# A change to a kernel

A Trainium2 kernel in Tile. Each change is traced through the code before it is run; then its result is given, and at the end why.

## The inputs

From the reference program:

~~~python
D_MODEL = 1024
BATCH = 1
SEQ = 512
DEPTH = 1
HEAD_DIM = 64
D_MIX = D_MODEL
A_HEADS = D_MIX // 2 // HEAD_DIM
A_KV = A_HEADS // 4
B_HEADS = D_MIX // 2 // HEAD_DIM
B_KV = B_HEADS // 4
D_A = A_HEADS * HEAD_DIM
D_B = B_HEADS * HEAD_DIM
KV_A = A_KV * HEAD_DIM
KV_B = B_KV * HEAD_DIM
N_HEADS_TOTAL = A_HEADS + B_HEADS
SWA_WINDOW = 128
ATTN_BLOCK = 128
CMP_LEN = 32
CMP_STRIDE = 16
CMP_HIDDEN = 256
SEL_LEN = 64
SEL_TOPK = 16
NSA_WINDOW = 512
NSA_Q_CHUNK = 32
N_NSA_BRANCHES = 3
N_BUCKETS = 32
MAX_DISTANCE = 128
FORCE_BONUS = 1e4
EPS = 1e-6
PROJ_SIZES = (D_A, KV_A, KV_A, D_A,
              D_B, KV_B, KV_B, KV_B, KV_B, KV_B, KV_B, D_B, B_HEADS * N_NSA_BRANCHES)
D_PROJ = sum(PROJ_SIZES)
kernel_name = "hybrid_swa_sink_nsa_adaln_block"
_drawn_inputs = setup_inputs
def setup_inputs(seed: int = 0) -> dict:
    key = jax.random.key(seed)
    ks = jax.random.split(key, 24)
    nrm = lambda k, shape, s: jax.random.normal(k, shape, jnp.float32) * s
    gain = lambda k, shape: 1.0 + 0.1 * jax.random.normal(k, shape, jnp.float32)
    L = DEPTH
    return {
        "x": nrm(ks[0], (BATCH, SEQ, D_MODEL), 1.0),
        "c": nrm(ks[1], (BATCH, D_MODEL), 1.0),
        "w_ada": nrm(ks[2], (L, D_MODEL, 3 * D_MODEL), 0.5 * D_MODEL ** -0.5),
        "b_ada": nrm(ks[3], (L, 3 * D_MODEL), 0.01),
        "norm_gain": gain(ks[4], (L, D_MODEL)),
        "w_in": nrm(ks[5], (L, D_MODEL, D_PROJ), D_MODEL ** -0.5),
        "b_nsa_gate": nrm(ks[6], (L, B_HEADS * N_NSA_BRANCHES), 0.1),
        "q_gain_a": gain(ks[7], (L, HEAD_DIM)),
        "k_gain_a": gain(ks[8], (L, HEAD_DIM)),
        "sinks": nrm(ks[9], (L, A_HEADS), 1.0),
        "q_gain_b": gain(ks[10], (L, HEAD_DIM)),
        "k_gain_cmp": gain(ks[11], (L, HEAD_DIM)),
        "k_gain_sel": gain(ks[12], (L, HEAD_DIM)),
        "k_gain_win": gain(ks[13], (L, HEAD_DIM)),
        "cmp_pos_k": nrm(ks[14], (L, CMP_LEN, HEAD_DIM), 0.5),
        "cmp_pos_v": nrm(ks[15], (L, CMP_LEN, HEAD_DIM), 0.5),
        "w_cmp_k1": nrm(ks[16], (L, CMP_LEN * HEAD_DIM, CMP_HIDDEN), (CMP_LEN * HEAD_DIM) ** -0.5),
        "w_cmp_k2": nrm(ks[17], (L, CMP_HIDDEN, HEAD_DIM), CMP_HIDDEN ** -0.5),
        "w_cmp_v1": nrm(ks[18], (L, CMP_LEN * HEAD_DIM, CMP_HIDDEN), (CMP_LEN * HEAD_DIM) ** -0.5),
        "w_cmp_v2": nrm(ks[19], (L, CMP_HIDDEN, HEAD_DIM), CMP_HIDDEN ** -0.5),
        "w_out": nrm(ks[20], (L, D_MIX, D_MODEL), D_MIX ** -0.5),
        "rel_bias": nrm(ks[21], (N_BUCKETS, N_HEADS_TOTAL), 0.5),
    }
def setup_inputs(seed=0):
    import zlib
    import numpy as np
    out = dict(_drawn_inputs(seed))
    spreads = {}
    factors = {'b_ada': 8.0,
     'norm_gain': 5.675,
     'b_nsa_gate': 8.0,
     'q_gain_a': 8.0,
     'k_gain_a': 8.0,
     'sinks': 40.15,
     'q_gain_b': 8.0,
     'k_gain_cmp': 8.0,
     'k_gain_sel': 8.0,
     'k_gain_win': 8.0,
     'cmp_pos_k': 8.0,
     'cmp_pos_v': 2.705,
     'w_cmp_k1': 5.355,
     'w_cmp_k2': 5.53,
     'rel_bias': 3.987}
    for name, (base, spread) in spreads.items():
        noise = np.random.default_rng([zlib.crc32(name.encode()), seed]).standard_normal(out[name].shape)
        drawn = base * np.exp(spread * noise) if base else spread * noise
        out[name] = __import__('jax').numpy.asarray(drawn.astype(out[name].dtype))
    for name, factor in factors.items():
        out[name] = (out[name] * factor).astype(out[name].dtype)
    return out
~~~

## The kernel

This version passes the check below. Parts that the changes do not touch are left out, as marked.

~~~python
from contextlib import ExitStack, contextmanager
import numpy as np
import concourse.bass as bass
import concourse.tile as tile
from concourse import mybir
from concourse._compat import with_exitstack
F32 = mybir.dt.float32
F32R = mybir.dt.float32r
I32 = mybir.dt.int32
BF16 = mybir.dt.bfloat16
AF = mybir.ActivationFunctionType
OP = mybir.AluOpType
AX = mybir.AxisListType
PSUM = bass.MemoryType.PSUM
DRAM = bass.MemoryType.DRAM
S, D, HD, NB = 512, 1024, 64, 4
EPS = 1e-6
BIG = 1e30
MAGIC = 0x5F3759DF
BUCKET_STARTS = [0, 1, 2, 3, 4, 5, 6, 7, 8, 9, 10, 11, 12, 13, 14, 15, 16, 19, 21, 24, 27, 31, 35, 40,
                 46, 52, 59, 67, 77, 87, 99, 113]
LINE = 640
GW = 280
AHEAD = 4
N1, N2 = 3, 9
ND = 20
NR = 4
LW = 5
MODPE = (1,)
MC = (1, 2, 1, 1, 1, 1, 1, 1)
WL_DVE = (0, 1, 2)
def rev(ap):
    dims = [list(e) for e in ap.ap]
    step, n = dims[-1]
    dims[-1] = [-step, n]
    return bass.AP(tensor=ap.tensor, offset=ap.offset + step * (n - 1), ap=dims)
class Stream:
    def __init__(self, gen):
        self.gen, self.done, self.debt = gen, False, 0.0
    def adv(self, us):
        self.debt += us
        while not self.done and self.debt > 0:
            try:
                self.debt -= next(self.gen)
            except StopIteration:
                self.done = True
    def drain(self):
        self.adv(1e9)
@contextmanager
def in_order(tc):
    traced = tc.nc.cur_bb.bb.instructions
    n = len(traced)
    yield
    info = mybir.DependencyInfo(mybir.DependencyClass.NoSync, mybir.DependencyReason.DATA)
    last = {}
    for i in tc.nc.cur_bb.bb.instructions[n:]:
        if i.engine in last:
            tc.add_manual_dep(i, last[i.engine].name, info, reason="in_order")
        last[i.engine] = i
@with_exitstack
def hybrid_layer_kernel(ctx, tc, A, out):
    nc = tc.nc
    PE, DVE, ACT, POOL, SP = nc.tensor, nc.vector, nc.scalar, nc.gpsimd, nc.sync
    dram = ctx.enter_context(tc.tile_pool(name="dram", bufs=1, space=DRAM))
    con = ctx.enter_context(tc.tile_pool(name="con", bufs=1))
    t2 = ctx.enter_context(tc.tile_pool(name="t2", bufs=33))
    rawp = ctx.enter_context(tc.tile_pool(name="rawp", bufs=5))
    pw = ctx.enter_context(tc.tile_pool(name="pw", bufs=4))
    sm = ctx.enter_context(tc.tile_pool(name="sm", bufs=2))
    def T2(dt, name):
        return t2.tile([128, S], dt, name=name, tag="t2")
    def rsqrt(v, n):
        yi = sm.tile([128, n], I32, name="n_yi")
        hv = sm.tile([128, n], F32, name="n_hv")
        p = sm.tile([128, n], F32, name="n_p")
        t = sm.tile([128, n], F32, name="n_t")
        y = sm.tile([128, n], F32, name="n_y")
        DVE.tensor_scalar(yi, v.bitcast(I32), 1, None, op0=OP.arith_shift_right)
        DVE.tensor_scalar(yi, yi, -1.0, float(MAGIC), op0=OP.mult, op1=OP.add)
        DVE.tensor_scalar(hv, v, -0.5, None, op0=OP.mult)
        cur = yi.bitcast(F32)
        DVE.tensor_tensor(p, hv, cur, op=OP.mult)
        for n in range(3):
            DVE.tensor_tensor(t, p, cur, op=OP.mult)
            DVE.scalar_tensor_tensor(y, t, 1.5, cur, op0=OP.add, op1=OP.mult)
            if n < 2:
                DVE.scalar_tensor_tensor(p, t, 1.5, p, op0=OP.add, op1=OP.mult)
            cur = y
        return y
    first = con.tile([128, 168], F32, name="first")
    cT, prm, ident = first[:, 0:8], first[:, 8:40], first[:, 40:168]
    rest = con.tile([128, 960], F32, name="rest")
    sml, anti = rest[:, 0:416], rest[:, 416:544]
    pos = rest[:, 544:576].rearrange("p (a b) -> p a b", a=2)
    w2 = rest[:, 576:832].rearrange("p (a b d) -> p a b d", a=2, b=2)
    cmask = rest[:, 832:960].rearrange("p (a b) -> p a b", a=NB)
    qga, kga, qgb, kgs, kgw, kgc = (sml[:, 64 * i:64 * i + 64] for i in range(6))
    bnsa, sinks = sml[:, 384:408], sml[:, 408:416]
    ident_r = con.tile([128, 128], F32R, name="ident_r")
    ones = con.tile([128, 1], F32, name="ones")
# ... lines 101 to 103 left out
    gacc = con.tile([128, D], F32, name="gacc")
    line_d = dram.tile([2, 8, LINE], F32, name="line_d")
    kg = con.tile([128, 4, HD], F32, name="kg")
    nsink = con.tile([128, 8], F32, name="nsink")
    sc_col = con.tile([128, 8], F32, name="sc_col")
    prm1 = con.tile([128, 8], F32, name="prm1")
    va = con.tile([128, NB, 128], F32, name="va")
    vs = con.tile([128, NB, 128], F32, name="vs")
    vw = con.tile([128, NB, 128], F32, name="vw")
    gsig = con.tile([128, NB, 24], F32, name="gsig")
    grev = con.tile([128, NB, 24], F32, name="grev")
# ... lines 115 to 120 left out
    def load_next():
        if pending:
            g, h = pending.pop(0)
            n = A["w_" + g].shape[3]
            t = rawp.tile([128, 4, GW], F32, name="raw")
            SP.dma_start(t[:, :, 0:n], A["w_" + g][h])
            raws[g, h] = t[:, :, 0:n]
    COL = ("kv_cmp", "z_a0", "z_a1", "z_b0", "z_b1", "o0", "o1", "o2", "o3")
# ... lines 129 to 132 left out
    def split(g, p):
        if g in COL:
            src = raws[g, p % 2][:, :, 128 * (p // 2):128 * (p // 2) + 128]
        else:
            src = raws[g, p // 2][:, 2 * (p % 2):2 * (p % 2) + 2, :]
        sh = [src.shape[1], src.shape[2]]
        view = lambda t: t[:, 0:sh[0] * sh[1]].rearrange("p (k n) -> p k n", k=sh[0])
        wh = view(pw.tile([128, 2 * GW], F32R, name="wh"))
        wl = view(pw.tile([128, 2 * GW], F32R, name="wl"))
        ACT.activation(wh, src, AF.Copy)
        (DVE if p in WL_DVE else POOL).tensor_tensor(wl, src, wh.bitcast(F32), op=OP.subtract)
        pieces[g, p] = (wh, wl)
        if p == 3 or (p == (2 if g in COL else 1)):
            load_next()
    def split_to(g, p, ahead):
        while split_done[0] < min(len(split_list), split_pos[g, p] + ahead + 1):
            n, q = split_list[split_done[0]]
            if not all((n, h) in raws for h in ((0, 1) if n in COL else (q // 2,))):
                break
            split(n, q)
            split_done[0] += 1
    st = ExitStack()
    stp = st.enter_context(tc.tile_pool(name="stp", bufs=1))
    ps_pj = ctx.enter_context(tc.tile_pool(name="ps_pj", bufs=2, space=PSUM))
    spb = st.enter_context(tc.tile_pool(name="spb", bufs=1, space=PSUM))
    xT = [stp.tile([128, S], F32, name=f"xT{k}") for k in range(8)]
    ada, wst = {}, {}
    ada_ring = stp.tile([128, NR, 8, 2, 128], F32, name="ada_ring")
    wst_ring = stp.tile([128, NR, 768], F32, name="wst_ring")
    def load_ada(k):
        ada[k] = ada_ring[:, k % NR]
        for e in range(2):
            SP.dma_start(ada[k][:, 4 * e:4 * e + 4], A["w_ada_ss"][k][:, 4 * e:4 * e + 4])
    def load_wst(k):
        wst[k] = wst_ring[:, k % NR]
        SP.dma_start(wst[k], A["w_qkv_a"][k])
    scz = con.tile([128, 8, 32], F32, name="scz")
    macc = {}
    def mod_dve(k):
        accs = [stp.tile([128, 2, 128], F32, name=f"macc{e}", bufs=2) for e in range(2)]
        macc[k] = accs[0]
        a = ada[k]
        for j in range(8):
            acc = accs[j % 2]
            if j < 2:
                DVE.tensor_scalar(acc, a[:, j], sc_col[:, j:j + 1], None, op0=OP.mult)
            else:
                DVE.scalar_tensor_tensor(acc, a[:, j], sc_col[:, j:j + 1], acc, op0=OP.mult, op1=OP.add)
            yield
        DVE.tensor_tensor(accs[0], accs[0], accs[1], op=OP.add)
    def mod_pe(k):
        pm = ps_pj.tile([128, 512], F32, name="pj")[:, 0:256]
        for j in range(8):
            c = j % 4
            if j == 4:
                yield
            PE.matmul(pm[32 * c:32 * c + 32, :], scz[:, j, :], ada[k][:, j].rearrange("p a b -> p (a b)"),
                      start=j < 4, stop=j >= 4, skip_group_check=True)
        macc[k] = stp.tile([128, 2, 128], F32, name="macc0", bufs=2)
        ACT.activation(macc[k].rearrange("p a b -> p (a b)"), pm, AF.Copy)
    pj_q = [spb.tile([128, 512], F32, name=f"sq{tb}") for tb in range(4)]
    pj_kv = [spb.tile([128, 2, 256], F32, name=f"skv{p}") for p in range(2)]
    bl = []
    lsb = {}
    def bias_line(a, b, bank):
        if b == 0:
            lsb[a] = rawp.tile([128, 4, GW], F32, name="raw").rearrange("p a b -> p (a b)")[0:8, 0:LINE]
        pl = bank[0:8, 0:320]
        PE.matmul(pl, bl[a][:, LINE:LINE + 8], bl[a][:, 320 * b:320 * b + 320], start=True, stop=True)
        yield
        ACT.activation(lsb[a][:, 320 * b:320 * b + 320], pl, AF.Copy)
    AB = con.tile([128, 8, 2], F32, name="AB")
    hf, y, ws = {}, {}, {}
    def mod_col(k):
        pc = ps_pj.tile([128, 512], F32, name="pj")
        for s in range(2):
            PE.matmul(pc[:, s:s + 1], macc[k][:, s, :], ones, start=True, stop=True)
        DVE.tensor_tensor(AB[:, k, 1:2], pc[:, 0:1], prm[:, k:k + 1], op=OP.add)
        DVE.scalar_tensor_tensor(AB[:, k, 0:1], pc[:, 1:2], prm1[:, k:k + 1], prm[:, 24 + k:25 + k],
                                 op0=OP.add, op1=OP.mult)
    def weights(k):
        wh = stp.tile([128, 768], F32R, name="swh", bufs=2)
        wl = stp.tile([128, 768], F32R, name="swl", bufs=2)
        ACT.activation(wh, wst[k], AF.Copy)
        POOL.tensor_tensor(wl, wst[k], wh.bitcast(F32), op=OP.subtract)
        ws[k] = wh, wl
    def scaled(k, eng, by, parts=(slice(0, S),)):
        y[k] = stp.tile([128, S], F32, name="y", bufs=3)
        for c in parts:
            eng.tensor_tensor(y[k][:, c], xT[k][:, c], by[:, c], op=OP.mult)
    def h_high(k, parts=(slice(0, S),)):
        hf[k] = T2(F32, "hf")
        for t in (hh[k], hf[k]):
            for c in parts:
                ACT.activation(t[:, c], y[k][:, c], AF.Identity, bias=AB[:, k, 1:2], scale=AB[:, k, 0:1])
    def h_low(k):
        DVE.tensor_tensor(hl[k], hf[k], hh[k].bitcast(F32), op=OP.subtract)
    def first_proj(k, n):
        h, w = ((hh[k], ws[k][0]), (hh[k], ws[k][1]), (hl[k], ws[k][0]))[n]
        f, l = k == 0 and n == 0, k == 7 and n == 2
        for tb in range(NB):
            lt = h[:, tb * 128:(tb + 1) * 128]
            PE.matmul(pj_q[tb], lt, w[:, 0:512], start=f, stop=l, skip_group_check=True)
            PE.matmul(pj_kv[tb // 2][:, tb % 2, :], lt, w[:, 512:768], start=f and tb % 2 == 0, stop=l,
                      skip_group_check=True)
    with in_order(tc):
        zero = con.tile([128, 512], BF16, name="zero")
# ... lines 240 to 242 left out
        for a in range(2):
            bl.append(rawp.tile([128, 4, GW], F32, name="raw").rearrange("p a b -> p (a b)")[:, 0:LINE + 8])
# ... lines 245 to 259 left out
        sacc = stp.tile([128, S], F32, name="sacc")
# ... lines 261 to 267 left out
        th = con.tile([128, 8], F32, name="th")
        ACT.activation(th, cT, AF.Tanh, scale=0.5)
        DVE.scalar_tensor_tensor(sc_col, th, 1.0, cT, op0=OP.add, op1=OP.mult)
        DVE.tensor_scalar(sc_col, sc_col, 0.5, None, op0=OP.mult)
# ... lines 272 to 278 left out
        pr = ps_pj.tile([128, 512], F32, name="pj")
        for tb in range(NB):
            PE.matmul(pr[:, tb:tb + 1], sacc[:, tb * 128:(tb + 1) * 128], ones, start=True, stop=True)
        sx = con.tile([128, NB], F32, name="sx")
# ... lines 283 to 291 left out
        rbp = ps_pj.tile([128, 512], F32, name="pj")
# ... lines 293 to 299 left out
        rb = stp.tile([128, S], F32, name="rb")
# ... lines 301 to 305 left out
        def mod_steps(k, n):
            if k < 8 and k not in MODPE:
                g = mods.setdefault(k, mod_dve(k))
                for _ in range(n):
                    next(g, None)
        mod_steps(1, 9)
        h_low(0)
        for k in range(8):
# ... lines 314 to 319 left out
            def nxt():
                if k == 7:
                    return
                if k == 0:
                    next(pm1, None)
                weights(k + 1)
                mod_steps(k + 1, 9)
# ... lines 327 to 333 left out
                if k < 6:
                    scaled(k + 2, POOL, rb)
            for p in range(3):
                if p == MC[k]:
                    nxt()
                if p == 2 and k >= 6:
                    split_to("kv_cmp", 2 * (k - 6) + 1, 0)
                if (k, p) != (0, 1):
# ... lines 342 to 345 left out
        DVE.tensor_tensor(kg[:, 3], qgb, kgc, op=OP.mult)
        DVE.tensor_scalar(kg[:, 0:3], kg[:, 0:3], -(HD ** -0.5), None, op0=OP.mult)
        DVE.tensor_scalar(kg[:, 3], kg[:, 3], HD ** -0.5, None, op0=OP.mult)
        DVE.tensor_scalar(nsink, sinks, -1.0, None, op0=OP.mult)
    qraw = [T2(F32, f"qraw{tb}") for tb in range(NB)]
    qsq = [T2(F32, f"qsq{tb}") for tb in range(NB)]
    kraw = T2(F32, "kraw").rearrange("p (a b d) -> p a b d", a=2, b=2)
    for tb in range(NB):
        ACT.activation(qsq[tb], pj_q[tb], AF.Square)
        if tb % 2:
            p = tb // 2
            DVE.tensor_copy(kraw[:, p], pj_kv[p][:, :, 0:128])
            ACT.activation(va[:, 2 * p:2 * p + 2, :], pj_kv[p][:, :, 128:256], AF.Copy)
    for tb in range(NB):
        if tb % 2:
            DVE.tensor_copy(qraw[tb], pj_q[tb])
        else:
            ACT.activation(qraw[tb], pj_q[tb], AF.Copy)
    st.close()
    mp = ctx.enter_context(tc.tile_pool(name="mp", bufs=1))
    ps_px = ctx.enter_context(tc.tile_pool(name="ps_px", bufs=1, space=PSUM))
    ps_t = ctx.enter_context(tc.tile_pool(name="ps_t", bufs=2, space=PSUM))
    ps_s = ctx.enter_context(tc.tile_pool(name="ps_s", bufs=2, space=PSUM))
    ps_o = ctx.enter_context(tc.tile_pool(name="ps_o", bufs=1, space=PSUM))
    def W2(name, shape=(128, 512)):
        return mp.tile(list(shape), F32, name=name, tag="w2", bufs=5)
    def PT():
        return ps_t.tile([128, 512], F32, name="pt")
    n_pj = [0]
    def PJ():
        n_pj[0] += 1
        return (ps_px if n_pj[0] % 3 == 0 else ps_pj).tile([128, 512], F32, name="pj")
    def unit_nat(g, tbs, n, bank):
        cost = 3 * max(n, 256) * 0.000425
        for t, tb in enumerate(tbs):
            for k in range(8):
                split_to(g, k // 2, AHEAD)
                wh, wl = pieces[g, k // 2]
                for m, (h, w) in enumerate(((hh[k], wh), (hh[k], wl), (hl[k], wh))):
                    PE.matmul(bank[:, t * n:(t + 1) * n], h[:, tb * 128:(tb + 1) * 128], w[:, k % 2, :],
                              start=k == 0 and m == 0, stop=k == 7 and m == 2)
                yield cost
    def unit_col(g, ch, bank, src=(hh, hl)):
        for k in range(8):
            split_to(g, 2 * ch + k // 4, AHEAD)
            wh, wl = (x[:, k % 4, :] for x in pieces[g, 2 * ch + k // 4])
            for m, (w, h) in enumerate(((wh, src[0][k]), (wh, src[1][k]), (wl, src[0][k]))):
                PE.matmul(bank, w, h, start=k == 0 and m == 0, stop=k == 7 and m == 2)
            yield 0.65
    qs = {}
    kT = {}
    for ty in range(3):
        for g in range(2):
            kT[ty, g] = mp.tile([128, 2, S], F32R, name=f"kT{ty}{g}")
    def sumsq(dst, src, nblk, on_act):
        sq = W2("sq")[:, 0:nblk * HD]
        if on_act:
            ACT.activation(sq.rearrange("p (a b) -> p a b", a=src.shape[1]) if len(src.shape) == 3 else sq,
                           src, AF.Square)
        else:
            POOL.tensor_tensor(sq, src, src, op=OP.mult)
        DVE.tensor_reduce(dst, sq.rearrange("p (b d) -> p b d", d=HD), AX.X, OP.add)
    def rnorm(ssq, n):
        DVE.tensor_scalar(ssq, ssq, 1.0 / HD, EPS, op0=OP.mult, op1=OP.add)
        return rsqrt(ssq, n)
    def q_scale(src, rn, blocks):
        qn = W2("qn", (128, 8, HD))
        DVE.tensor_tensor(qn, src.rearrange("p (b d) -> p b d", d=HD), rn[:, :, None].to_broadcast([128, 8, HD]),
                          op=OP.mult)
        qc = mp.tile([128, 8, 2, HD], F32R, name="qc", tag="qc", bufs=2)
        ACT.activation(qc[:, :, 0, :], qn, AF.Copy)
        DVE.tensor_tensor(qc[:, :, 1, :], qn, qc[:, :, 0, :].bitcast(F32), op=OP.subtract)
        yield 0.0
        for half in range(2):
            pt = PT()
            for b in range(4):
                PE.transpose(pt[:, b * 128:(b + 1) * 128].bitcast(F32R),
                             qc[:, 4 * half + b].rearrange("p a d -> p (a d)"), ident_r)
            for b in range(4):
                h, tb = blocks[4 * half + b]
                if h not in qs:
                    qs[h] = T2(F32R, f"qs{h}")
                dst = qs[h][:, tb * 128:(tb + 1) * 128]
                src_ = rev(pt[:, b * 128:(b + 1) * 128])
                if b % 2:
                    DVE.tensor_copy(dst, src_)
                else:
                    ACT.activation(dst, src_, AF.Copy)
            yield 0.44
    def k_scale(ty, p, src, rn):
        kn = W2("kn", (128, 4, HD))
        for t in range(2):
            DVE.tensor_tensor(kn[:, 2 * t:2 * t + 2], src[:, t].rearrange("p (g d) -> p g d", d=HD),
                              rn[:, 2 * t:2 * t + 2, None].to_broadcast([128, 2, HD]), op=OP.mult)
        DVE.tensor_tensor(kn, kn, kg[:, ty:ty + 1, :].to_broadcast([128, 4, HD]), op=OP.mult)
        kc = mp.tile([128, 2, 4, HD], F32R, name="kc", tag="qc", bufs=2)
        ACT.activation(kc[:, 0], kn, AF.Copy)
        DVE.tensor_tensor(kc[:, 1], kn, kc[:, 0].bitcast(F32), op=OP.subtract)
        yield 0.0
        pt = PT()
        for hl_ in range(2):
            for t in range(2):
                PE.transpose(pt[:, (2 * hl_ + t) * 128:(2 * hl_ + t + 1) * 128].bitcast(F32R),
                             kc[:, hl_, 2 * t:2 * t + 2].rearrange("p g d -> p (g d)"), ident_r)
        for g in range(2):
            src_ = pt[64 * g:64 * g + 64, :].rearrange("p (a t) -> p a t", a=2)
            ACT.activation(kT[ty, g][0:64, :, 256 * p:256 * p + 256], src_, AF.Copy)
            DVE.tensor_copy(kT[ty, g][64:128, :, 256 * p:256 * p + 256], src_)
        yield 0.44
    def prep_a():
        ss = sm.tile([128, 40], F32, name="ss_a")
        for tb in range(NB):
            DVE.tensor_reduce(ss[:, 8 * tb:8 * tb + 8], qsq[tb].rearrange("p (b d) -> p b d", d=HD), AX.X, OP.add)
        sumsq(ss[:, 32:40], kraw.rearrange("p a b d -> p (a b d)"), 8, True)
        rn = rnorm(ss, 40)
        yield 0.0
        for p in range(2):
            yield from k_scale(0, p, kraw[:, p], rn[:, 32 + 4 * p:36 + 4 * p])
        for tb in range(NB):
            yield from q_scale(qraw[tb], rn[:, 8 * tb:8 * tb + 8], [(h, tb) for h in range(8)])
    X, vc, PTc = {}, {}, {}
    def cmp_x(kv, bank):
        tt = T2(F32, "cmpt").rearrange("p (g u) -> p g u", g=2)
        for g in range(2):
            for par in range(2):
                src = bank[64 * g:64 * g + 64, par:512:2]
                dst = tt[64 * par:64 * par + 64, g, :]
                if g:
                    DVE.tensor_copy(dst, src)
                else:
                    ACT.activation(dst, src, AF.Copy)
        x = mp.tile([128, 16, 2, 32], F32, name="pp", bufs=3)
        POOL.memset(x[:, :, :, 31:32], 0.0)
        base = tt[:, :, 0:1]
        part = [list(e) for e in base.ap][0]
# ... lines 481 to 484 left out
    def cmp_mlp():
        ph = ps_s.tile([128, 512], F32, name="s")
        for q in range(4):
            for i in range(4):
                ii = 4 * q + i
                for kv in range(2):
                    PE.matmul(ph[64 * kv:64 * kv + 64, 0:256], X[kv][:, ii].rearrange("p g n -> p (g n)"),
                              raws[f"cmp{kv}", q][:, i, :], start=ii == 0, stop=ii == 15, skip_group_check=True)
            yield 1.9
            load_next()
            load_next()
        th_ = W2("cth", (128, 256))
        ACT.activation(th_, ph[:, 0:256], AF.Tanh, scale=0.5)
        sh = W2("csh", (128, 256))
        DVE.scalar_tensor_tensor(sh, th_, 1.0, ph[:, 0:256], op0=OP.add, op1=OP.mult)
        yield 0.0
        pt = PT()
        for hc in range(2):
            PE.transpose(pt[:, 128 * hc:128 * hc + 128], sh[:, 128 * hc:128 * hc + 128], ident)
        sT = W2("csT", (128, 2, 64))
        sTv = W2("csTv", (128, 2, 2, 4, 32))
        ptv = pt[:, 0:256].rearrange("p (c n) -> p c n", c=2)
        ACT.activation(sT, ptv[:, :, 0:64], AF.Copy, scale=0.5)
        for hc in range(2):
            DVE.tensor_scalar(sTv[:, hc], ptv[:, hc, 64:128].rearrange("p (g n) -> p g n", g=2)[:, :, None, :]
                              .to_broadcast([128, 2, 4, 32]), 0.5, None, op0=OP.mult)
        yield 0.25
        po = ps_s.tile([128, 512], F32, name="s")
        for hc in range(2):
            PE.matmul(po[0:64, 0:64], sT[:, hc, :], w2[:, 0, hc, :], start=hc == 0, stop=hc == 1)
        pv = ps_s.tile([128, 512], F32, name="s")
        for g in range(2):
            for hc in range(2):
                PE.matmul(pv[:, 64 * g:64 * g + 64], sTv[:, hc, g].rearrange("p r n -> p (r n)"), w2[:, 1, hc, :],
                          start=hc == 0, stop=hc == 1)
        for g in range(2):
            vc[g] = mp.tile([128, HD], F32, name=f"vc{g}")
            ACT.activation(vc[g], pv[:, 64 * g:64 * g + 64], AF.Copy)
        kcn = mp.tile([64, 2, HD], F32, name="kcn")
        sq = mp.tile([64, HD], F32, name="kcsq")
        ssk = sm.tile([128, 1], F32, name="ssk")
        DVE.memset(ssk, 1.0)
        ACT.activation(sq, po[0:64, 0:64], AF.Square, accum_out=ssk[0:64, :])
        rn = rnorm(ssk, 1)
        DVE.scalar_tensor_tensor(kcn, po[0:64, None, 0:64].to_broadcast([64, 2, HD]), rn[0:64, :],
                                 kg[0:64, 3:4, :].to_broadcast([64, 2, HD]), op0=OP.mult, op1=OP.mult)
        yield 1.3
        pt = PT()
        PE.transpose(pt[:, 0:64], kcn.rearrange("p a d -> p (a d)"), ident[0:64, 0:64])
        kTc = mp.tile([128, 2, 32], F32, name="kTc")
        DVE.tensor_copy(kTc.rearrange("p g n -> p (g n)"), pt[:, 0:64])
        yield 0.1
        X["kTc"] = kTc
    def cmp_attn():
        kTc = X["kTc"]
        L = [mp.tile([128, 2, 2, 128], F32, name="pa", bufs=3) for _ in range(2)]
        for g in range(2):
            ps = ps_s.tile([128, 512], F32, name="s")
            for r in range(4):
                PE.matmul(ps[32 * r:32 * r + 32, :], kTc[:, g, :], qs[8 + 4 * g + r].bitcast(F32),
                          start=True, stop=True)
            st_ = W2("cst")
            ACT.activation(st_.rearrange("p (i q) -> p i q", i=NB), rev(ps.rearrange("p (i q) -> p i q", i=NB)), AF.Copy)
            yield 0.95
            pt = PT()
            for i in range(NB):
                PE.transpose(pt[:, 128 * i:128 * i + 128], st_[:, 128 * i:128 * i + 128], ident)
            for i in range(NB):
                DVE.tensor_tensor(L[i // 2][:, i % 2, g].rearrange("p (r n) -> p r n", r=4),
                                  pt[:, 128 * i:128 * i + 128].rearrange("p (r n) -> p r n", r=4),
                                  cmask[:, i:i + 1, :].to_broadcast([128, 4, 32]), op=OP.add)
            yield 0.44
        for e in range(2):
            Lv = L[e].rearrange("p i g (r n) -> p (i g r) n", n=32)
            m = sm.tile([128, 16], F32, name="cm")
            DVE.tensor_reduce(m, Lv, AX.X, OP.max)
            DVE.tensor_scalar(m, m, -1e25, None, op0=OP.max)
            DVE.tensor_tensor(Lv, Lv, m[:, :, None].to_broadcast([128, 16, 32]), op=OP.subtract)
            ACT.activation(Lv, Lv, AF.Exp)
            dn = sm.tile([128, 16], F32, name="cd")
            DVE.tensor_reduce(dn, Lv, AX.X, OP.add)
            DVE.tensor_scalar(dn, dn, 1e-30, None, op0=OP.max)
            DVE.reciprocal(dn, dn)
            DVE.tensor_tensor(dn.rearrange("p (i h) -> p i h", i=2), dn.rearrange("p (i h) -> p i h", i=2),
                              gsig[:, 2 * e:2 * e + 2].rearrange("p i (h c) -> p i h c", c=3)[:, :, :, 0], op=OP.mult)
            POOL.tensor_tensor(Lv, Lv, dn[:, :, None].to_broadcast([128, 16, 32]), op=OP.mult)
        yield 0.0
        for g in range(2):
            pt = PT()
            for i in range(NB):
                PE.transpose(pt[:, 128 * i:128 * i + 128], L[i // 2][:, i % 2, g, :], ident)
            PTc[g] = T2(F32, f"ptc{g}")
            ACT.activation(PTc[g], pt, AF.Copy)
            yield 0.44
    def gate_slice(q):
        g = gacc[:, 256 * q:256 * q + 256]
        for j in range(8):
            a = raws[f"gate{q}", j // 4][:, j % 4]
            if j == 0:
                POOL.tensor_scalar(g, a, sc_col[:, 0:1], None, op0=OP.mult)
            else:
                t = mp.tile([128, 256], F32, name="gt", bufs=4)
                POOL.tensor_scalar(t, a, sc_col[:, j:j + 1], None, op0=OP.mult)
                POOL.tensor_tensor(g, g, t, op=OP.add)
            if j % 4 == 3:
                load_next()
            yield 0.0
    posts = []
    def with_posts(gen):
        for cost in gen:
            if posts:
                c = next(posts[0], None)
                if c is None:
                    posts.pop(0)
                else:
                    cost += c
            yield cost
    def flush_posts():
        while posts:
            yield from posts.pop(0)
    def post_kv_sel(p, bv):
        ACT.activation(vs[:, 2 * p:2 * p + 2, :], bv[:, :, 128:256], AF.Copy)
        ss = sm.tile([128, 4], F32, name="ss_k")
        sumsq(ss, bv[:, :, 0:128], 4, True)
        rn = rnorm(ss, 4)
        yield from k_scale(1, p, bv[:, :, 0:128], rn)
    def post_kv_win(p, kr):
        ss = sm.tile([128, 4], F32, name="ss_k")
        sumsq(ss, kr, 4, True)
        rn = rnorm(ss, 4)
        yield from k_scale(2, p, kr, rn)
    def post_gate():
        gs = gsig.rearrange("p a b -> p (a b)")
        ACT.activation(gs, gs, AF.Tanh, scale=0.5)
        DVE.tensor_scalar(gs, gs, 0.5, 0.5, op0=OP.mult, op1=OP.add)
        pt = PT()
        PE.matmul(pt[:, 0:96], anti, gs, start=True, stop=True)
        DVE.tensor_copy(grev.rearrange("p a b -> p (a b)"), pt[:, 0:96])
        yield 0.2
    def post_q(b, half, p):
        ss = sm.tile([128, 8], F32, name="ss_q")
        sumsq(ss, b, 8, True)
        rn = rnorm(ss, 8)
        yield from q_scale(b, rn, [(8 + 4 * half + h, 2 * p + t) for t in range(2) for h in range(4)])
    def gen1():
# ... lines 630 to 638 left out
        for p in range(2):
            kr = W2("kr", (128, 2, 128))
            for t in range(2):
                tb = 2 * p + t
                b = PJ()
                yield from with_posts(unit_nat("kv_win_g", (tb,), GW, b))
                ACT.activation(vw[:, tb, :], b[:, 128:256], AF.Copy)
                DVE.tensor_tensor(gsig[:, tb, :], b[:, 256:280], bnsa, op=OP.add)
                DVE.tensor_copy(kr[:, t, :], b[:, 0:128])
            posts.insert(0, post_kv_win(p, kr))
# ... lines 649 to 657 left out
    def post_z(n, b):
        t = W2("zth")
        ACT.activation(t, b, AF.Tanh, scale=0.5)
        z = W2("sza") if n < 4 else T2(F32, "szb")
        DVE.scalar_tensor_tensor(z, t, 1.0, b, op0=OP.add, op1=OP.mult)
        yield 0.0
        if n < 4:
            make_y(n, o_a[n], z)
        else:
            sz[n - 4] = z
    yh, yl = {}, {}
    def make_y(c, o, z):
        yf = W2("yf")
        DVE.scalar_tensor_tensor(yf, o, 0.5, z, op0=OP.mult, op1=OP.mult)
        yh[c], yl[c] = T2(F32R, f"yh{c}"), T2(F32R, f"yl{c}")
        ACT.activation(yh[c], yf, AF.Copy)
        DVE.tensor_tensor(yl[c], yf, yh[c].bitcast(F32), op=OP.subtract)
    def gen2():
        posts.append(cmp_attn())
        for q in range(4):
            posts.append(gate_slice(q))
        for n in range(8):
            b = PJ()
            yield from with_posts(unit_col(f"z_{'ab'[n // 4]}{n % 4 // 2}", n % 2, b))
            posts.insert(0, post_z(n, b))
        yield from flush_posts()
    bias = {}
    def load_bias_a(r):
        t = mp.tile([128, 2, 256], F32, name="bias", bufs=4)
        for g in range(2):
            src = line_d[0, 4 * g + r:4 * g + r + 1, :]
            SP.dma_start(t[:, g, :], bass.AP(tensor=src.tensor, offset=src.offset + 256, ap=[[1, 128], [1, 256]]))
        bias["a", r] = t
    def load_bias_b(r):
        for g in range(2):
            t = mp.tile([128, 512], F32, name="bias", bufs=4)
            src = line_d[1, 4 * g + r:4 * g + r + 1, :]
            SP.dma_start(t, bass.AP(tensor=src.tensor, offset=src.offset, ap=[[1, 128], [1, 512]]))
            bias["b", r, g] = t
    def slot_scores(sl):
        kind, r, br, i = sl["id"]
        lo = max(0, i - 1) * 128 if kind == "a" else 0
        w = (i + 1) * 128 - lo
        P = mp.tile([128, 2, 256], F32, name="pa", bufs=3) if kind == "a" else mp.tile([128, 2, 512], F32, name="pp", bufs=3)
        nm = sm.tile([128, 2], F32, name="nm", bufs=4)
        dn = sm.tile([128, 2], F32, name="dn", bufs=4)
        ps_a = ps_s.tile([128, 512], F32, name="s") if kind == "a" else None
        for g in range(2):
            h = (0 if kind == "a" else 8) + 4 * g + r
            ps = ps_a[:, 256 * g:256 * g + w] if kind == "a" else ps_s.tile([128, 512], F32, name="s")[:, 0:w]
            k = kT[br, g]
            for hl_ in range(2):
                PE.matmul(ps, qs[h][:, 128 * i:128 * i + 128], k[:, hl_, lo:lo + w], start=hl_ == 0, stop=hl_ == 1)
            if kind == "a":
                bt, init = bias["a", r][:, g, 256 - w:256], nsink[:, h:h + 1]
            else:
                bt, init = bias["b", r, g][:, 512 - w:512], 3e38
            DVE.tensor_tensor_reduce(out=P[:, g, 0:w], in0=ps, in1=bt, scale=1.0, scalar=init,
                                     op0=OP.add, op1=OP.min, accum_out=nm[:, g:g + 1])
        if kind == "a":
            es = sm.tile([128, 2], F32, name="es", bufs=4)
            DVE.tensor_tensor(es, nm, sinks[:, r:8:4], op=OP.add)
            sl["es"] = es
        for g in range(2):
            ACT.activation(P[:, g, 0:w], P[:, g, 0:w], AF.Exp, bias=nm[:, g:g + 1], scale=-1.0,
                           accum_out=dn[:, g:g + 1])
        if kind == "a":
            ACT.activation(es, es, AF.Exp)
        sl.update(P=P, dn=dn, w=w, lo=lo)
    def slot_scale(sl):
        kind, r, br, i = sl["id"]
        P, dn, w = sl["P"], sl["dn"], sl["w"]
        if kind == "a":
            DVE.tensor_tensor(dn, dn, sl["es"], op=OP.add)
        rr = sm.tile([128, 2], F32, name="rr", bufs=4)
        DVE.reciprocal(rr, dn)
        if kind == "b":
            DVE.tensor_tensor(rr, rr, grev.rearrange("p i (g r c) -> p i g r c", g=2, c=3)[:, i, :, r, br], op=OP.mult)
        for g in range(2):
            DVE.tensor_scalar(P[:, g, 0:w], P[:, g, 0:w], rr[:, g:g + 1], None, op0=OP.mult)
    def slot_trans(sl):
        kind, r, br, i = sl["id"]
        P, w = sl["P"], sl["w"]
        nb = w // 128
        T = mp.tile([128, 2, 4, 128], F32, name="ptT", bufs=3)
        if kind == "a":
            pt = PT()
            for g in range(2):
                for b in range(nb):
                    PE.transpose(pt[:, (nb * g + b) * 128:(nb * g + b + 1) * 128], P[:, g, b * 128:(b + 1) * 128], ident)
            ACT.copy(T[:, :, 0:nb, :],
                                                    rev(pt[:, 0:2 * nb * 128].rearrange("p (g b q) -> p g b q", g=2, b=nb)))
        else:
            for g in range(2):
                pt = PT()
                for b in range(nb):
                    PE.transpose(pt[:, b * 128:(b + 1) * 128], P[:, g, b * 128:(b + 1) * 128], ident)
                ACT.copy(T[:, g, 0:nb, :], rev(pt[:, 0:nb * 128].rearrange("p (b q) -> p b q", b=nb)))
        sl["T"] = T
    po = {}
    def slot_pv(sl):
        kind, r, br, i = sl["id"]
        if (kind, r) not in po:
            po[kind, r] = ps_o.tile([128, 512], F32, name="po")
        o = po[kind, r]
        v = (va, vs, vw)[br]
        nb, j0 = sl["w"] // 128, sl["lo"] // 128
        last = kind == "a"
        first_of = kind == "a" or (br == 1 and i == 0)
        for b in range(nb):
            for g in range(2):
                PE.matmul(o[64 * g:64 * g + 64, 128 * i:128 * i + 128], v[:, j0 + b, 64 * g:64 * g + 64],
                          sl["T"][:, g, b, :], start=first_of and b == 0, stop=last and b == nb - 1,
                          skip_group_check=True)
        if i == NB - 1 and br in (0, 2):
            if kind == "b":
                for g in range(2):
                    PE.matmul(o[64 * g:64 * g + 64, :], vc[g][32 * r:32 * r + 32, :],
                              PTc[g][32 * r:32 * r + 32, :], start=False, stop=True, skip_group_check=True)
            if kind == "a":
                o_a[r] = T2(F32, f"oa{r}")
                ACT.activation(o_a[r], o, AF.Copy)
            elif r in sz:
                make_y(4 + r, o, sz[r])
            else:
                o_a["b", r] = T2(F32, f"ob{r}")
                ACT.activation(o_a["b", r], o, AF.Copy)
    def run(slots, stream, per):
        n = len(slots)
        for t in range(n + 3):
            if t < n:
                kind, r, br, i = slots[t]["id"]
                if kind == "a" and i == 0 and r >= 2:
                    load_bias_b(r - 2)
            if 0 <= t - 2 < n:
                slot_trans(slots[t - 2])
            if 0 <= t - 1 < n:
                slot_scale(slots[t - 1])
            if t < n:
                slot_scores(slots[t])
            stream.adv(per / 2)
            if 0 <= t - 3 < n and t % 2 == 0:
                for u in (t - 4, t - 3):
                    slot_pv(slots[u])
                    kind, r, br, i = slots[u]["id"]
                    if i == NB - 1 and kind == "b" and br == 2 and r + 2 < 4:
                        load_bias_b(r + 2)
            stream.adv(per / 2)
    for r in range(4):
        load_bias_a(r)
    s1 = Stream(gen1())
    pa = prep_a()
    for cost in pa:
        s1.adv(max(cost, 0.5))
    run([{"id": ("a", r, 0, i)} for r in range(4) for i in range(NB)], s1, 3.6)
    s1.drain()
    s2 = Stream(gen2())
    run([{"id": ("b", r, br, i)} for r in range(4) for br in (1, 2) for i in range(NB)], s2, 1.3)
    s2.drain()
    for r in range(4):
        if 4 + r not in yh:
            make_y(4 + r, o_a["b", r], sz[r])
    gate = con.tile([128, 8], F32, name="gate")
    pg = PJ()
    for n in range(8):
        xr = mp.tile([128, S], F32, name="xr", tag="qc", bufs=2)
        ACT.dma_start(xr, A["xT"][n])
        b = PJ()
        for k, _ in enumerate(unit_col(f"o{n // 2}", n % 2, b, (yh, yl))):
            if n == 0:
                PE.matmul(pg[:, k:k + 1], gacc[:, 128 * k:128 * k + 128], ones, start=True, stop=True)
        if n == 0:
            DVE.tensor_tensor(gate, pg[:, 0:8], prm[:, 16:24], op=OP.add)
        f = W2("fin")
        DVE.scalar_tensor_tensor(f, b, gate[:, n:n + 1], xr, op0=OP.mult, op1=OP.add)
        SP.dma_start(out[n], f)
def _layout(inp):
# ... lines 835 to 868 left out
    w2 = np.stack([g("w_cmp_k2")[0].reshape(2, 128, 64), g("w_cmp_v2")[0].reshape(2, 128, 64)]).transpose(2, 0, 1, 3)
    t = np.arange(S).reshape(NB, 128).T[:, :, None]
    cmask = np.where(16 * np.arange(32)[None, None, :] + 31 <= t, 0.0, -BIG).astype(np.float32)
    a["rest"] = cc(np.concatenate([np.broadcast_to(smalls, (128, 416)), eye[::-1], pos.reshape(128, -1),
                                   w2.reshape(128, -1), cmask.reshape(128, -1)], axis=1))
    dist = 511 - np.arange(LINE)
    bucket = np.searchsorted(BUCKET_STARTS, np.maximum(dist, 0), side="right") - 1
    bias = []
    for n, ok in enumerate(((dist >= 0) & (dist < 128), dist >= 0)):
        oh = np.zeros((33, LINE), np.float32)
        oh[bucket[ok], np.nonzero(ok)[0]] = -1.0
        oh[32, ~ok] = BIG
        rb = np.concatenate([g("rel_bias")[:, 8 * n:8 * n + 8], np.ones((1, 8), np.float32)])
        bias.append(np.concatenate([oh, rb], axis=1))
    a["bias"] = cc(np.stack(bias))
    return a
def kernel(**inputs):
    import concourse.bacc as bacc
    from concourse.bass_utils import run_bass_kernel_spmd
    nc = bacc.Bacc("TRN2", target_bir_lowering=False, num_devices=1)
    arrays, aps = {}, {}
    for name, arr in _layout(inputs).items():
        arrays[f"in_{name}"] = arr
        aps[name] = nc.dram_tensor(f"in_{name}", arr.shape, mybir.dt.from_np(arr.dtype), kind="ExternalInput").ap()
    out = nc.dram_tensor("out_dram", (8, 128, S), F32, kind="ExternalOutput").ap()
    with tile.TileContext(nc, auto_bufs=True) as tc:
        hybrid_layer_kernel(tc, aps, out)
    r = run_bass_kernel_spmd(nc, [arrays], core_ids=[0])
    return np.ascontiguousarray(r.results[0]["out_dram"].reshape(D, S).T).reshape(1, S, D)
~~~

## The check

Each version is built for the chip and then run in the instruction-level simulator with its race detector on. The run must end, and the outputs must be finite and agree with the reference within bounds. A version can fail by a data race, a semaphore race, a deadlock, NaN or inf, wrong values, a read of memory that it has not written, or a refusal by the build. The simulator fills memory that was never written with NaN and refuses most reads of bytes that still belong to an earlier tile. Tile gives a tile its slot at its first write; tiles of one tag take their slots in the order in which the code first writes them, while other ready work may be reordered; a deadlock over slots is found when the kernel is built.

## Change 1, to the kernel above

~~~diff
--- before.py
+++ after.py
@@ -24,7 +24,7 @@
 AHEAD = 4
 N1, N2 = 3, 9
 ND = 20
-NR = 4
+NR = 3
 LW = 5
 MODPE = (1,)
 MC = (1, 2, 1, 1, 1, 1, 1, 1)
@@ -65,7 +65,7 @@
     con = ctx.enter_context(tc.tile_pool(name="con", bufs=1))
     t2 = ctx.enter_context(tc.tile_pool(name="t2", bufs=33))
     rawp = ctx.enter_context(tc.tile_pool(name="rawp", bufs=5))
-    pw = ctx.enter_context(tc.tile_pool(name="pw", bufs=4))
+    pw = ctx.enter_context(tc.tile_pool(name="pw", bufs=6))
     sm = ctx.enter_context(tc.tile_pool(name="sm", bufs=2))
     def T2(dt, name):
         return t2.tile([128, S], dt, name=name, tag="t2")
@@ -891,7 +891,7 @@
         arrays[f"in_{name}"] = arr
         aps[name] = nc.dram_tensor(f"in_{name}", arr.shape, mybir.dt.from_np(arr.dtype), kind="ExternalInput").ap()
     out = nc.dram_tensor("out_dram", (8, 128, S), F32, kind="ExternalOutput").ap()
-    with tile.TileContext(nc, auto_bufs=True) as tc:
+    with tile.TileContext(nc) as tc:
         hybrid_layer_kernel(tc, aps, out)
     r = run_bass_kernel_spmd(nc, [arrays], core_ids=[0])
     return np.ascontiguousarray(r.results[0]["out_dram"].reshape(D, S).T).reshape(1, S, D)
~~~

### Trace

1. The hunks in order.
   - `NR = 4` to `NR = 3`: in the printed lines, the second dimension of `ada_ring` and `wst_ring`, and the `k % NR` indices in `load_ada` and `load_wst`.
   - `pw` from `bufs=4` to `bufs=6`: tags `wh` and `wl`, each `[128, 560]` F32R.
   - `TileContext(nc, auto_bufs=True)` to `TileContext(nc)`: buffer counts of all pools. No PSUM declaration, semaphore or operand is edited.

2. Ring indices. With NR = 3, k = 0, 1, 2 use slots 0, 1, 2; k = 3 uses 0; k = 7 uses 1. Does a later load overwrite a slice still to be read? `ada[k] = ada_ring[:, k % NR]` rebinds per k, and Tile orders a DMA write behind reads already traced on those bytes. The trace-order danger is a load of k+3 traced before `mod_dve(k)`, `mod_pe(k)` or `weights(k)` reads slot k. Those load calls are in left-out lines (240 to 305, 314 to 333), with `nxt` partly unseen. If their distance is written with NR, it follows the constant; the printed lines show no fixed distance of 4. No fault is established.

3. `mod_pe(1)` reads `ada[1]` through generator `pm1`, half before its `yield` and half on `next(pm1, None)` at k = 0. Slot 1 is next claimed by k = 4. The k = 4 load call is unseen, so this remains a possibility only.

4. Piece slots. `split_to(g, k // 2, AHEAD)` creates pieces through position pos + 4, so pos to pos + 4 is five live pieces in trace order. Six slots per tag hold them: at pos = 0, pieces 0 to 4 use five slots; at pos = 1, piece 5 takes the sixth; at pos = 2, piece 6 takes the first, whose reads in position 0 are already traced. The slot cycle suspicion closes with `bufs=6`.

5. Space. Does the declared layout fit now that counts are taken as written? Bytes per partition, small tiles padded to 32.
   - `con`, printed tiles: first 672, rest 3840, ident_r 512, ones 32, gacc 4096, kg 1024, nsink/sc_col/prm1 96, va/vs/vw 6144, gsig/grev 768, scz 1024, AB 64, zero 1024, th/sx/gate 96: 19392.
   - `t2`: 33 × 2048 = 67584.
   - `rawp`: 5 × 4480 = 22400.
   - `pw`: 2 × 6 × 2240 = 26880, formerly 17920.
   - `sm`: rsqrt tags 5 × 2 × 160 = 1600, ss_a 320, ssk 64, cm and cd 256, ss_k and ss_q 128, nm/dn/es/rr 512: 2880.
   - Outer sum: 139136.

6. First phase, `stp`: xT 16384, ada_ring 3 × 8192 = 24576, wst_ring 3 × 3072 = 9216, macc0/macc1 4096, swh/swl 12288, y 6144, sacc 2048, rb 2048: 76800. Total 215936. The Trainium skill's SBUF page gives about 208 KiB usable, 212992 bytes, after the descriptor scratch. The excess is about 3,000 before unseen tiles.

7. Second phase, after `st.close()`, `mp`: w2 10240, six kT 24576, tag qc 8192, pp 12288, pa 6144, gt 4096, bias 8192, ptT 12288, vc0/vc1 512, kcn 512, kcsq 256, kTc 256: 87552. Total 226688, which is 13696 above 212992 and 2688 below the full 229376 of active memory.

8. This count must be squared with the passing version. Its declared totals are 139136 − 8960 + 76800 + 11264 = 218240 and 226688 − 8960 = 217728, both above 212992 too. Either `auto_bufs=True` lowered the real counts or the reserve is smaller than 16 KiB. The first reading removes the only thing making the kernel fit; the second must also admit 8960 bytes more in the second phase. The Trainium skill does not say what the option does, so this is strong but not certain.

9. Remaining places. The second-phase PSUM pools declare pj 2, px 1, pt 2, s 2, po 1: eight banks. The first phase is pj 2, sq 4, skv 2: eight banks, each at most 2 KiB. Those fit without the option. Two-deep `n_*` tags in `rsqrt` are consumed inside one call, except `y`: in `prep_a`, `rn` is read across later yields while `s1.adv` can run other `rnorm` calls. A third `n_y` would wait until one of the two slots is free, `rn`'s or the second's; that wait could tighten with counts as written, but gen1 is partly left out, so no cycle is shown.

10. Weighing: the piece ring closes and the load ring is open only through unseen calls. The space excess would be met first, at build, on every schedule: 226688 bytes against about 212992. The forecast is a build refusal for lack of SBUF; the doubt is the real limit, since the passing declarations also exceed the stated one.

Verdict before the run: the build refuses it (chance of passing: 27 in 100).

### Result

The version was refused by the build.

~~~text
ValueError: Not enough space for pool "stp" with 75 kb per partition, max_allocated=0 in MemoryType.SB. There was 71.96875 kb per partition left
  Pool allocated at kernel.py:155
  line 895, in kernel: hybrid_layer_kernel(tc, aps, out)
~~~

## Why change 1 failed

Another version passed the same check. Against the failing version (the hunks that bear on the fault; 7 others are left out):

~~~diff
--- before.py
+++ after.py
@@ -21,10 +21,10 @@
                  46, 52, 59, 67, 77, 87, 99, 113]
 LINE = 640
 GW = 280
-AHEAD = 4
+AHEAD = 6
 N1, N2 = 3, 9
 ND = 20
-NR = 3
+NR = 4
 LW = 5
 MODPE = (1,)
 MC = (1, 2, 1, 1, 1, 1, 1, 1)
@@ -63,9 +63,9 @@
     PE, DVE, ACT, POOL, SP = nc.tensor, nc.vector, nc.scalar, nc.gpsimd, nc.sync
     dram = ctx.enter_context(tc.tile_pool(name="dram", bufs=1, space=DRAM))
     con = ctx.enter_context(tc.tile_pool(name="con", bufs=1))
-    t2 = ctx.enter_context(tc.tile_pool(name="t2", bufs=33))
+    t2 = ctx.enter_context(tc.tile_pool(name="t2", bufs=31))
     rawp = ctx.enter_context(tc.tile_pool(name="rawp", bufs=5))
-    pw = ctx.enter_context(tc.tile_pool(name="pw", bufs=6))
+    pw = ctx.enter_context(tc.tile_pool(name="pw", bufs=4))
     sm = ctx.enter_context(tc.tile_pool(name="sm", bufs=2))
     def T2(dt, name):
         return t2.tile([128, S], dt, name=name, tag="t2")
@@ -891,7 +923,7 @@
         arrays[f"in_{name}"] = arr
         aps[name] = nc.dram_tensor(f"in_{name}", arr.shape, mybir.dt.from_np(arr.dtype), kind="ExternalInput").ap()
     out = nc.dram_tensor("out_dram", (8, 128, S), F32, kind="ExternalOutput").ap()
-    with tile.TileContext(nc) as tc:
+    with tile.TileContext(nc, auto_bufs=True) as tc:
         hybrid_layer_kernel(tc, aps, out)
     r = run_bass_kernel_spmd(nc, [arrays], core_ids=[0])
     return np.ascontiguousarray(r.results[0]["out_dram"].reshape(D, S).T).reshape(1, S, D)
~~~

The build stops when pool `stp` is allocated. With `tile.TileContext(nc)` the counts apply as declared, and the message measures them: `stp` needs 75 kb and 71.96875 kb is left.

- `stp` sums to 76800 bytes with `NR = 3`, exactly 75 KiB.
- The outer pools printed sum to 139136, including `pw` at `bufs=6` (26880).
- Of the about 208 KiB usable in the SBUF page, about 72 KiB would remain. The message leaves 73696.
- The shortfall is 3104 bytes.

`NR = 3` saved 11264 bytes and `pw` cost 8960. With `pw` still at 4, `stp` would fit, but `mp` (87552) would not fit in the remaining 82656 (not run).

The passing kernel declares `stp` at 88064 against the same 82656, so `auto_bufs=True` protected it, likely by fitting the counts to the space. The repair restores that option, and it is a real cure. Its `bufs=31` and `pw` `bufs=4` free 13056 bytes, leaving 86752 before anything its left-out hunks add, still below the 88064 of `stp` with `NR = 4`. The smaller counts alone would not do.

The deciding rule, that pools open together must fit in what is left, comes from the message; the size comes from the SBUF page.

On a chip. The build refuses this version, so no program exists and nothing reaches a chip.

The trace in hindsight. The forecast was right. Steps 5 and 6 decided it; their sums recount exactly, and 75 KiB is the message's own figure.

Step 4 does not hold for the pieces that `unit_nat` reads: "whose reads in position 0 are already traced". `unit_nat("kv_win_g", (tb,), GW, b)` runs once per `tb` and reads `pieces[g, 0]` again, so up to eight pieces can be live if the raws are loaded. The result does not settle this.

Step 10 is false in its figure for what is met first, "226688 bytes against about 212992". The refusal comes at `stp`, with 215936.

Step 8's doubt is settled: the reserve holds, and the option made the passing kernel fit. Steps 2, 3 and 9 rest partly on left-out lines and stay open.

To carry over. When a change removes `auto_bufs=True` or raises `bufs`, add up the declared pools that are open together in each phase against the 208 KiB usable. Do the same sum for the passing version, to see whether the option was what made it fit.
